# A change to a kernel

A Trainium2 kernel in raw Bass. Each change is traced through the code before it is run; then its result is given, and at the end why.

## The inputs

From the reference program:

~~~python
D_MODEL = 1024
BATCH = 1
SEQ = 512
DEPTH = 1
HEAD_DIM = 64
A_HEADS = 8
A_KV_HEADS = 2
A_WINDOW = 128
B_HEADS = 8
B_KV_GROUPS = 2
CMP_BLOCK = 32
CMP_STRIDE = 16
CMP_HIDDEN = 256
SLC_BLOCK = 64
SLC_TOPK = 16
NSA_WINDOW = 512
NUM_BUCKETS = 32
MAX_DISTANCE = 128
D_FF = 2816
CONV_WIDTH = 3
Q_BLOCK = 128
EPS = 1e-6
NEG = -1e30
BIG = 1e30
A_Q_DIM = A_HEADS * HEAD_DIM
A_KV_DIM = A_KV_HEADS * HEAD_DIM
B_Q_DIM = B_HEADS * HEAD_DIM
B_KV_DIM = B_KV_GROUPS * HEAD_DIM
B_GATE_DIM = 3 * B_HEADS
IN_SPLITS = (A_Q_DIM, A_KV_DIM, A_KV_DIM, B_Q_DIM, B_KV_DIM, B_KV_DIM, B_KV_DIM, B_KV_DIM, B_KV_DIM, B_KV_DIM, B_GATE_DIM, D_MODEL, D_MODEL)
IN_DIM = sum(IN_SPLITS)
IN_OFFSETS = tuple(int(o) for o in np.cumsum(IN_SPLITS)[:-1])
MEM_TOKENS = 256
ROPE_THETA = 10000.0
RMS_EPS = 1e-6
NEG_INF = -1e30
MLA_HEADS = 8
Q_LORA = 256
KV_LORA = 128
MLA_NOPE = 64
MLA_ROPE = 32
MLA_QK = MLA_NOPE + MLA_ROPE
MLA_V = 64
MLA_W = MLA_HEADS * MLA_V
DIFF_HEADS = 4
DIFF_D = 32
def setup_inputs(seed=0):
    out = dict(first_inputs(seed))
    for name, value in second_inputs(seed + 1).items():
        if name != "x":
            out[name + "_2"] = value
    return out
def setup_inputs(seed=0):
    import zlib
    import numpy as np
    out = dict(_drawn_inputs(seed))
    spreads = {}
    factors = {'norm_mix': 8.0,
     'attn_sinks': 8.0,
     'cmp_pos_k': 8.0,
     'norm_ffn': 3.42,
     'conv_b': 6.588,
     'norm_g_2': 8.0,
     'mla_q_norm_g_2': 8.0,
     'mla_kv_norm_g_2': 8.0,
     'mla_qn_g_2': 8.0,
     'mla_kn_g_2': 8.0,
     'diff_qn_g_2': 8.0,
     'diff_kn_g_2': 8.0,
     'diff_lambda_2': 3.683,
     'diff_subln_g_2': 8.0,
     'mem_norm_g_2': 8.0,
     'mem_qn_g_2': 8.0,
     'mem_kn_g_2': 8.0}
    for name, (base, spread) in spreads.items():
        noise = np.random.default_rng([zlib.crc32(name.encode()), seed]).standard_normal(out[name].shape)
        drawn = base * np.exp(spread * noise) if base else spread * noise
        out[name] = __import__('jax').numpy.asarray(drawn.astype(out[name].dtype))
    for name, factor in factors.items():
        out[name] = (out[name] * factor).astype(out[name].dtype)
    return out
~~~

## The kernel

This version passes the check below. Parts that the changes do not touch are left out, as marked.

~~~python
import math
import numpy as np
import concourse.bass as bass
from concourse import mybir
F = mybir.dt.float32
R = mybir.dt.float32r
I32 = mybir.dt.int32
ALU = mybir.AluOpType
ACT = mybir.ActivationFunctionType
AX = mybir.AxisListType
P = 128
SEQ = 512
NT = SEQ // P
# ... lines 14 to 23 left out
EPS = 1e-6
# ... lines 25 to 29 left out
def fills(i):
    return FILL.get(i, []) + TAIL.get(i, [])
# ... lines 32 to 53 left out
for _n, _c in [("g_mix", 8), ("g_ffn", 8), ("g_final", 8), ("g_2", 8), ("g_mem", 8), ("g_q2", 2),
               ("g_kv2", 1), ("subln", 1), ("pos_k", 32), ("pos_v", 32), ("qn_t", 1), ("kn_t", 1), ("conv", 4 * 2 * NF)]:
# ... lines 56 to 65 left out
class Chain:
    def __init__(self, eng, sem):
        self.eng, self.sem, self.n = eng, sem, 0
    def link(self, ins):
        self.n += 1
        ins.then_inc(self.sem, 1)
        self.eng.wait_ge(self.sem, self.n)
def build(nc, t, out):
    from contextlib import ExitStack
    ctx = ExitStack()
    with ctx:
        def sb(name, shape, dt=F):
            return ctx.enter_context(nc.sbuf_tensor(name, shape, dt))
        def sem(name):
            return ctx.enter_context(nc.semaphore(name))
# ... lines 81 to 89 left out
        PB = sb("PB", [P, 7 * SEQ])
        TRI = sb("TRI", [P, SEQ])
        IDN = sb("IDN", [P, P])
        ONE = sb("ONE", [P, P])
        BONE = sb("BONE", [P, P])
# ... lines 95 to 102 left out
        SS = sb("SS", [P, 64])
# ... lines 104 to 107 left out
        PS = ctx.enter_context(nc.psum_tensor("PS", [P, 8, SEQ], F))
# ... lines 109 to 117 left out
        YT, YSQ = PB[:, 5 * SEQ:6 * SEQ], PB[:, 6 * SEQ:7 * SEQ]
        W2 = YT.rearrange("p (w h n) -> p w h n", w=2, h=2)
# ... lines 120 to 129 left out
        def col(name, j=0):
            return CL[:, COL[name] + j:COL[name] + j + 1]
        def row(name, n):
            return RW[:, ROW[name]:ROW[name] + n]
        ld_x = [sem(f"ld_x{j}") for j in range(4)]
        ld_cols, ld_small, ld_mem, ld_bias = sem("ld_cols"), sem("ld_small"), sem("ld_mem"), [sem("ld_bias0"), sem("ld_bias1")]
        ld_oh, ld_tbl, ld_cmp, st_rows, ld_w2 = sem("ld_oh"), sem("ld_tbl"), sem("ld_cmp"), sem("st_rows"), sem("ld_w2")
        raw_loaded = [sem("raw_loaded0"), sem("raw_loaded1")]
        split_hi, split_lo, unit_used = sem("split_hi"), sem("split_lo"), sem("unit_used")
        consts, dve_step, act_step = sem("consts"), sem("dve_step"), sem("act_step")
        n_sq, n_acc, n_tot, n_rin, n_rstd, n_hi, n_lo, scaled = [sem("norm_" + s) for s in
            ("sq", "acc", "tot", "rin", "rstd", "hi", "lo", "scaled")]
        SCALED = dict(proj=0, merge=11, ffn=19, z=19 + 2 * NF)
        ga_done, ga_sig, ua_half, ua_done, ld_xr = [sem(s) for s in ("ga_done", "ga_sig", "ua_half", "ua_done", "ld_xr")]
        spread, mem_sq = sem("spread"), sem("mem_sq")
        mem_hi, mem_lo = sem("mem_hi"), sem("mem_lo")
        mla_sq = sem("mla_sq")
        oh_mm, oh_ev, tbl_ready = sem("oh_mm"), sem("oh_ev"), sem("tbl_ready")
        ang_ready = sem("ang_ready")
        sin_ready = sem("sin_ready")
        proj_hi, proj_out = sem("proj_hi"), sem("proj_out")
        wide = sem("wide")
        late_hi, late_lo = sem("late_hi"), sem("late_lo")
        v_hi, v_lo = sem("v_hi"), sem("v_lo")
        cb_built, cb_hi, cb_lo = sem("cb_built"), sem("cb_hi"), sem("cb_lo")
        gelu_done, gelu_t, gelu_copied, cmp_mm, cmp_hi, cmp_lo = [sem(s) for s in
            ("gelu_done", "gelu_t", "gelu_copied", "cmp_mm", "cmp_hi", "cmp_lo")]
        merge_act, merge_dve = sem("merge_act"), sem("merge_dve")
        x1_done, x2_done = sem("x1_done"), sem("x2_done")
        ffn_act, ffn_dve = sem("ffn_act"), sem("ffn_dve")
        h_tok, h_sq, h_v, h_rin, h_rs, h_nrm, h_tr, h_hi, h_lo = [sem("head_" + s) for s in
            ("tok", "sq", "v", "rin", "rs", "nrm", "tr", "hi", "lo")]
        z_done, lam_sum, lam_exp, vm_hi, vm_lo = [sem(s) for s in ("z_done", "lam_sum", "lam_exp", "vm_hi", "vm_lo")]
        y_out, stored = sem("y_out"), sem("stored")
        diag = sem("diag")
# ... lines 165 to 172 stand in the diff
        WITH_CMP = dict(spans=CAUSAL["spans"] + [(0, 32)] * 4,
                        place=CAUSAL["place"] + [(2, 256 + 32 * q_) for q_ in range(4)], groups=[[1, 4, 5, 6, 7], [0, 2], [3]])
        WINDOW = dict(spans=[(0, 128), (0, 256), (128, 256), (256, 256)],
                      place=[(0, 0), (0, 128), (1, 0), (1, 256)], groups=[[0, 1], [2, 3]])
        MEMORY = dict(spans=[(0, 256)] * 4, place=[(0, 0), (0, 256), (1, 0), (1, 256)], groups=[[0, 1], [2, 3]])
        V_AT = 11
        PT_AB = (14, 18)
        KC = 0
        K_AT = {8: (8, 23), 9: (9, 8), 10: (10, 23)}
        LATE_K = 6
        def key_raw(tile):
            return FX[64 * (tile - 9):64 * (tile - 9) + 64, 5, :]
        CB = (18, 14)
        def turned_slot(name, m):
            if name != "ab":
                return GROUP[name][1][m["n"] % 2]
            return PT_AB[m["i"] % 2] if m["i"] else 18
# ... lines 190 to 198 left out
        for y, (blk, r, g) in enumerate(heads):
            rows = slice(g * DH, g * DH + DH)
            base = dict(qs=part(g, 4 * blk + r), y=y, rows=rows, ytile=4 * blk + r, bank=6 + y % 2, bias=y, h=4 * g + r, scale=DH ** -0.5)
            if blk == 0:
                ab.append(dict(base, kind="bias", ks=[part(w, K_AT[8][g]) for w in (0, 1)], v=[vtok(w, 0) for w in (0, 1)],
                               nkb=4, kb=window_kb, b0=[128, 0, 0, 0], sink=True, first=True, last=True, **WINDOW))
            else:
                for b, tile in ((1, 9), (2, 10)):
                    ab.append(dict(base, kind="bias", ks=[part(w, K_AT[tile][g]) for w in (0, 1)],
                                   v=[vtok(w, b) for w in (0, 1)], nkb=4, kb=causal_kb,
                                   b0=[384 - 128 * q_ for q_ in range(4)], gate=12 * g + 3 * r + b,
                                   first=b == 1, last=b == 2, **(WITH_CMP if b == 1 else CAUSAL)))
# ... lines 211 to 213 left out
        dm = []
        for h in range(4):
            for m in range(2):
# ... lines 217 to 219 left out
                dm.append(dict(kind="bias", h=h, q=[part(w, DQ + h // 2)[rows] for w in (0, 1)],
# ... lines 221 to 224 left out
                               bank=6 + h % 2, first=m == 1, last=m == 1, mode=("hold", "sub")[m], diff=True, **CAUSAL))
        for h in range(4):
# ... lines 227 to 229 left out
            dm.append(dict(kind="bias", b0=[0, 0, 0, 0], h=h, q=[part(w, MQ + h // 2)[rows] for w in (0, 1)],
# ... lines 231 to 233 left out
                           ytile=Y_DM + 2 + h // 2, ztile=6 + h // 2, bank=6 + h % 2, first=True, last=True, **MEMORY))
        dm = [m for n, h in DM_ORDER for m in (dm[2 * h:2 * h + 2] if n == "diff" else dm[8 + h:9 + h])]
        for n, m in enumerate([m for m in dm if m["last"]]):
            m["y"], m["bank"] = n, 6 + n % 2
        mla = []
        for h in range(NH):
            lv = [cat(w, LV, 4).rearrange("p (t n) -> p t n", t=NT) for w in (0, 1)]
            mla.append(dict(kind="bias", q=[part(w, LQ + h)[0:96] for w in (0, 1)],
# ... lines 242 to 245 left out
                            bank=6 + h % 2, first=True, last=True, **CAUSAL))
        for maps in (ab, dm, mla):
            n = ng = nt = 0
            s_bank, t_bank = {}, {}
            for i, m in enumerate(maps):
                m["g0"], m["t0"] = ng, nt
                m["s_free"], m["t_free"] = [], []
                for g, qs in enumerate(m["groups"]):
                    b = m["place"][qs[0]][0]
                    m["s_free"].append(s_bank.get(b))
                    ng += 1
                    s_bank[b] = ("biased", ng)
                    if m.get("mode") != "hold":
                        m["t_free"].append(t_bank.get(b))
                        nt += 1
                        t_bank[b] = nt
                m["g1"], m["t1"] = ng, nt
                m["n0"] = m["t0"] - max(0, i - 8) if maps is ab else m["t0"]
                m["i"], m["prev"] = i, maps[i - 1]
                m["prev2"] = maps[i - 2]["t1"] if i >= 2 else 0
                if m.get("mode") != "hold":
                    n += 1
                m["n"] = n
                if maps is mla or maps is dm and not m.get("diff"):
                    m["yf"] = 1 + len([n for n in maps[:i] if "yf" in n])
                at, m["p"] = 0, []
                for k0, nk in m["spans"]:
                    m["p"].append(at)
                    at += nk
        for m in dm + mla:
            m["pack"] = True
        GROUP = {"ab": (ab, PT_AB), "dm": (dm, PT_DM), "mla": (mla, PT_L)}
        def diff_tile(maps, i):
# ... lines 279 to 285 stand in the diff
            if q >= 4:
                return YT[:, (m["i"] % 2) * P + 32 * (q - 4):(m["i"] % 2) * P + 32 * (q - 3)]
            return prob(m)[:, m["p"][q]:m["p"][q] + m["spans"][q][1]]
        def prob_cmp(m):
            return YT[:, (m["i"] % 2) * P:(m["i"] % 2 + 1) * P]
        def turned_cmp(m):
            return FX[:, 1, (m["i"] % 2) * P:(m["i"] % 2 + 1) * P]
        def v_cmp(q):
            return FX[:, 0, q * P:(q + 1) * P]
        def bias_of(m, q):
            if q >= 4:
                return BCMP[:, m["h"], 56 - 8 * q:88 - 8 * q]
            return bias_row(m)[:, m["b0"][q]:m["b0"][q] + m["spans"][q][1]]
        def bias_row(m):
            if "bias" in m:
                return FX[:, 2 + m["bias"] % 2, :]
            return TRI[:, :]
# ... lines 303 to 308 left out
        HEADS = [
# ... lines 310 to 313 left out
            dict(nt=4, n=416, parts=[(0, 1, 256), (256, 1, 128)], rope=None, kr=True,
                 turn=[(0, 128), (128, 128), (256, 128)], tiles=[*CQ, CKV], rt=R_TWO,
                 gain=[col("g_q2", 0), col("g_q2", 1), col("g_kv2", 0)]),
# ... lines 317 to 363 left out
        def gain_at(name, i, s):
            return col(name, 2 * i + s) if isinstance(i, int) else CL[:, bass.ds(2 * i + (s + COL[name]), 1)]
# ... lines 366 to 370 left out
        def _(sp):
# ... lines 372 to 378 left out
            for c in range(2, UNIT["wout"] + 1):
# ... lines 380 to 384 left out
                elif c < UNIT["ua"]:
                    kind, n = GC[c - UNIT["gc"]]
                    src = w[17 + n] if kind == "cmp" else w[25 + 3 * n]
                elif c < UNIT["merge"]:
                    n = 27 + 6 * (c - UNIT["ua"])
                    dst, src = halves, w[n:n + 4:3, :, 0:512].rearrange("u p c -> p u c")
                elif c < UNIT["wout"]:
# ... lines 392 to 404 left out
            for c in range(UNIT["tok2"] // 2 * 2, NU):
# ... lines 406 to 409 left out
                elif UNIT["zq"] <= c < UNIT["wout2"]:
# ... lines 411 to 415 left out
        def _(pool):
            pool.memset(IDN[:, :], 0.0)
            pool.memset(TRI[:, :], 0.0)
            pool.memset(BONE[:, :], 0.0)
            pool.memset(ONE[:, :], 1.0).then_inc(consts, 1)
            pool.wait_ge(consts, 1)
            pool.affine_select(out=IDN[:, :], in_=IDN[:, :], compare_op=ALU.not_equal, fill=1.0, base=0,
# ... lines 423 to 426 left out
            pool.memset(BONE[0:64, 0:64], 1.0).then_inc(consts, 1)
            pool.wait_ge(consts, 3)
            pool.memset(BONE[64:128, 64:128], 1.0).then_inc(consts, 1)
# ... lines 430 to 436 left out
        def _(act):
# ... lines 438 to 447 left out
            def norm_tile(k, i, s, done=None):
# ... lines 449 to 452 left out
                if done is not None:
# ... lines 454 to 458 left out
            def norm_root(n, *bufs):
                act.wait_ge(n_rin, n)
                for b in bufs:
                    ins = act.activation(b, b, ACT.Sqrt)
# ... lines 463 to 468 left out
            for kt in range(KT):
                if kt % 2 == 0:
                    act.wait_ge(ld_x[kt // 2], 16)
                act.activation(HHI[:, kt, :], X[:, kt, :], ACT.Copy, scale=col("g_mix", kt)).then_inc(n_hi, 1)
# ... lines 473 to 537 left out
            ins.then_inc(v_hi, 1)
            blocks_high(1)
            def gate_a(n):
                act.wait_ge(ga_done, n + 1)
                act.activation(X[:, n, :], X[:, n, :], ACT.Tanh, scale=0.5).then_inc(ga_sig, 1)
            u = UNIT["gc"]
            for c in range(len(AHEAD)):
                stream(u + c + 2)
                if c == 0:
                    act.wait_ge(spread, 16 * 11)
                    bias_load(0)
                    bias_load(1)
                for h in (2 * c, 2 * c + 1):
                    act.dma_start(BCMP[:, h, :], bias_c[h]).then_inc(ld_cmp, 16)
            def attention(name):
                maps, pts = GROUP[name]
                A = ATT[name]
# ... lines 555 to 562 stand in the diff
                            act.wait_ge(A["pv"], m["n"] - 2)
                        if name == "ab" and i - 1 == 0:
                            used(gc_unit("cmp", 3))
                        if name == "ab" and i - 1 == 1:
                            act.wait_ge(A["pv"], 1)
                        if name == "ab" and i - 1 == 2:
                            used(gc_unit("cmp", 7))
                        pt = turned_slot(name, m)
                        for g, qs in enumerate(m["groups"]):
                            act.wait_ge(A["turned"], m["t0"] + g + 1)
                            for q in [q for q in qs if q <= 4]:
                                for to, src in turned_aps(m, pt, q, 0):
                                    ins = act.activation(to, src, ACT.Copy)
                            ins.then_inc(A["p_hi"], 1)
                    if name == "ab" and i == LAST_CMP + 2:
                        act.wait_ge(gelu_t, 1)
                        act.activation(FX[:, 7, :], PS[:, 2, :], ACT.Copy).then_inc(gelu_copied, 1)
# ... lines 580 to 592 left out
                    if i + 1 < len(maps):
# ... lines 594 to 601 left out
                        if m.get("sink"):
# ... lines 603 to 605 left out
                        if "bias" in m and m["last"] and m["bias"] + 1 < 16 and m["bias"] >= 1:
# ... lines 607 to 618 left out
                    if name == "ab" and UA_FILL.get(i - 1, 0) % 2:
# ... lines 620 to 622 left out
                    if tile is not None:
                        act.wait_ge(dm_y, tile + 1)
                        act.activation(hi(Y_DM + tile), YT, ACT.Copy).then_inc(dm_hi, 1)
                    if 0 <= i - 2 < len(maps) and maps[i - 2]["last"]:
# ... lines 627 to 629 left out
                        if name == "ab":
                            act.activation(yt[rows, :], PS[rows, m["bank"], :], ACT.Copy).then_inc(A["y_hi"], 1)
                        elif m.get("diff"):
                            if m["h"] == 2:
                                act.wait_ge(dm_lo, 1)
                            act.activation(YT[rows, :], PS[rows, m["bank"], :], ACT.Copy).then_inc(A["y_hi"], 1)
                            if m["h"] % 2:
                                act.wait_ge(A["y_hi"], m["y"] + 1)
                                act.activation(YSQ, YT, ACT.Square).then_inc(dm_sq, 1)
                        else:
                            act.wait_ge(A["y_f"], m["yf"])
                            act.activation(yt[rows, :], PS[rows, m["bank"], :], ACT.Copy).then_inc(A["y_hi"], 1)
# ... lines 642 to 658 left out
            def memory_high():
                used(UNIT["down"] + 21)
                for kt in range(KT):
                    act.activation(mem_part[0][:, kt, :], memx[:, 256 * kt:256 * kt + 256], ACT.Copy,
                                   scale=col("g_mem", kt)).then_inc(mem_hi, 1)
# ... lines 664 to 722 left out
            def head_root(k):
                act.wait_ge(h_rin, k + 1)
                n = 64 if k < 4 else 16
                act.activation(SS[:, 0:n], SS[:, 0:n], ACT.Sqrt).then_inc(h_rs, 1)
            def head_hi(k):
                h = HEADS[k]
                act.wait_ge(h_tr, k + 1)
                for j, tile in enumerate(h["tiles"]):
                    w = h["turn"][0][1]
                    if h.get("memk"):
                        ins = act.activation(hi(tile), PS[:, 4, :], ACT.Copy, scale=h["gain"][j])
                    elif "gain" in h:
# ... lines 735 to 739 left out
            def mla_squares(k):
# ... lines 741 to 744 left out
                for tk in range(NT):
                    if kpart:
                        act.activation(MLA_SQ[:, tk, :, 64:96], KR[:, tk, None, :].broadcast_to([P, 4, 32]), ACT.Square)
# ... lines 748 to 808 left out
            act.wait_ge(k_mm, 1)
# ... lines 810 to 812 left out
            act.wait_ge(k_mm, 2)
# ... lines 814 to 824 left out
            attention("dm")
# ... lines 826 to 840 left out
        def _(dve):
            chain = Chain(dve, dve_step)
            link = chain.link
            def norm_tile(k, i, s):
# ... lines 845 to 848 left out
                for m in range(per):
# ... lines 850 to 853 left out
                    dve.tensor_tensor(ACC[m], ACC[m], SQ[n % 2], ALU.add).then_inc(n_acc, 1)
            def mean_inverse(dst, src):
                link(dve.tensor_scalar(dst, src, 1.0 / D, EPS, ALU.mult, ALU.add))
                return dve.reciprocal(dst, dst)
            def scale(bank):
                dve.tensor_tensor(PS[:, bank, :], PS[:, bank, :], RSTD, ALU.mult).then_inc(scaled, 1)
# ... lines 860 to 868 left out
            for kt in range(KT):
                dve.wait_ge(n_hi, kt + 1)
                dve.scalar_tensor_tensor(out=HLO[:, kt, :], in0=X[:, kt, :], scalar=col("g_mix", kt),
                                         in1=HHI[:, kt, :].bitcast(F), op0=ALU.mult, op1=ALU.subtract).then_inc(n_lo, 1)
            weight_low(1)
            for kt in range(KT):
# ... lines 875 to 877 left out
                dve.tensor_tensor(ACC[0], ACC[0], SQ[kt % 2], ALU.add).then_inc(n_acc, 1)
# ... lines 879 to 911 left out
            def blocks(w):
                for g in range(2):
                    rows = slice(64 * g, 64 * g + 64)
                    for par in range(2):
# ... lines 916 to 918 left out
                        ins = dve.tensor_tensor(cb[64 * par:64 * par + 64, :, g, 0:N_CMP], src,
                                                pos[:, :, None].broadcast_to([64, 16, N_CMP]), ALU.add)
# ... lines 921 to 942 left out
            def biased(A, m):
                pr = prob(m)
                if m["i"] and m["prev"].get("mode") == "sub":
# ... lines 946 to 948 left out
                if m.get("cmp") is not None and m["bias"] == 8:
# ... lines 950 to 953 left out
                for g, qs in enumerate(m["groups"]):
                    dve.wait_ge(A["scores"], m["g0"] + g + 1)
                    for q in qs:
                        (b, o), (_, nk) = m["place"][q], m["spans"][q]
                        init = NSINK[:, m["h"]:m["h"] + 1] if m.get("sink") else 3e38
                        ins = dve.tensor_tensor_reduce(prob_of(m, q), PS[:, b, o:o + nk], bias_of(m, q), -m["scale"], init,
                                                       ALU.add, ALU.min, stat(m, NMAX)[:, q:q + 1])
                    ins.then_inc(A["biased"], 1)
            def normed(A, m):
                pr = prob(m)
                dve.wait_ge(A["exped"], m["i"] + 1)
                if m.get("sink"):
                    link(dve.tensor_tensor(stat(m, SUM), stat(m, SUM), stat(m, SINK), ALU.add))
                link(dve.reciprocal(stat(m, WT), stat(m, SUM)))
# ... lines 968 to 976 left out
                if m.get("mode") == "sub":
                    link(dve.tensor_tensor(stat(m, WT), stat(m, WT), LAM[:, 0:1].broadcast_to([P, NT]), ALU.mult))
                for qs in m["groups"][:2] if "ks" in m else m["groups"]:
                    for q in qs:
                        if q >= 4:
                            if q == 4:
                                p4 = prob_cmp(m).rearrange("p (q c) -> p q c", q=NT)
                                ins = dve.tensor_tensor(p4, p4, c4[:, :, None].broadcast_to([P, NT, 32]), ALU.mult)
# ... lines 985 to 987 left out
                        if m.get("mode") == "sub":
                            o = PB[:, (1 - m["i"] % 2) * 1280:(2 - m["i"] % 2) * 1280][:, m["p"][q]:m["p"][q] + m["spans"][q][1]]
                            ins = dve.scalar_tensor_tensor(out=ap, in0=ap, scalar=w, in1=o, op0=ALU.mult, op1=ALU.add)
                        else:
                            ins = dve.tensor_scalar(ap, ap, w, None, ALU.mult)
                    if m.get("mode") != "hold":
                        ins.then_inc(A["normed"], 1)
                if m.get("mode") == "hold":
                    link(ins)
            def attention(name):
                maps, pts = GROUP[name]
                A = ATT[name]
                for i in range(-1, len(maps) + (2 if name == "ab" else 3)):
                    steps = [(biased, i + 1), (normed, i)]
                    for f, j in (steps[::-1] if name == "dm" else steps):
                        if 0 <= j < len(maps):
                            f(A, maps[j])
                    if name == "ab" and i == LAST_CMP + 3:
                        dve.wait_ge(cmp_hi, 1)
                        for g in range(2):
                            rows, kc = slice(64 * g, 64 * g + 64), slice(KC + 32 * g, KC + 32 * g + 32)
                            for half in (slice(0, 64), slice(64, 128)):
                                low_from_psum(lo(22)[half, kc], hi(22)[rows, kc], PS[rows, 2, 64 * g:64 * g + 32])
                        for q in range(NT):
                            ins = dve.tensor_copy(v_cmp(q)[32 * q:32 * q + 32, :], PS[0:32, 2, P:2 * P])
# ... lines 1013 to 1021 stand in the diff
                        m = maps[i - 3]
                        rows = m["rows"]
                        dve.wait_ge(A["y_hi"], m["y"] + 1)
                        low_from_psum(lo(m["ytile"])[rows, :], hi(m["ytile"])[rows, :], PS[rows, m["bank"], :]).then_inc(A["y_lo"], 1)
                    if 0 <= i - 1 < len(maps) and maps[i - 1].get("mode") != "hold":
                        m = maps[i - 1]
                        pt = turned_slot(name, m)
                        for g, qs in enumerate(m["groups"]):
                            dve.wait_ge(A["p_hi"], m["t0"] + g + 1)
                            for q in [q for q in qs if q < 4]:
                                for (to_lo, src), (to_hi, _) in zip(turned_aps(m, pt, q, 1), turned_aps(m, pt, q, 0)):
                                    ins = low_from_psum(to_lo, to_hi, src)
                            ins.then_inc(A["p_lo"], 1)
                    if name == "ab":
                        for kind, n in fills(i - 1):
                            if kind == "ga":
# ... lines 1038 to 1047 left out
                    if name == "ab" and i - 1 in UA_FILL:
# ... lines 1049 to 1052 left out
                            dve.wait_ge(ua_half, n // 2 + 1)
                        dve.wait_ge(ga_sig, n + 1)
                        dve.scalar_tensor_tensor(out=X[:, n, :], in0=X[:, n, :], scalar=1.0, in1=PS[:, ua_bank(n), :],
                                                 op0=ALU.add, op1=ALU.mult).then_inc(ua_done, 1)
                    if tile is not None:
                        dve.wait_ge(dm_hi, tile + 1)
                        low_from_psum(lo(Y_DM + tile), hi(Y_DM + tile), YT).then_inc(dm_lo, 1)
                    if 0 <= i - 2 < len(maps) and maps[i - 2]["last"]:
                        m = maps[i - 2]
                        rows, yh, yl = m["rows"], hi(m["ytile"]), lo(m["ytile"])
                        ps = PS[rows, m["bank"], :]
                        if name == "ab":
                            dve.wait_ge(A["y_hi"], m["y"] + 1)
                            low_from_psum(yl[rows, :], yh[rows, :], ps).then_inc(A["y_lo"], 1)
                        elif not m.get("diff"):
                            dve.wait_ge(A["pv"], m["n"])
                            dve.tensor_tensor(ps, ps, FX[rows, m["ztile"], :], ALU.mult).then_inc(A["y_f"], 1)
# ... lines 1070 to 1078 stand in the diff
                ang = COS[:, :, 0:16]
                link(dve.tensor_tensor(ang, KR[:, :, 0:1].broadcast_to([P, NT, 16]),
                                       row("inv", 16)[:, None, :].broadcast_to([P, NT, 16]), ALU.mult))
                magic = 1.5 * 2.0 ** 23
                c1, c2, c3 = 6.28125, float(np.float32(2 * math.pi - 6.28125)), 0.0
                c3 = 2 * math.pi - c1 - c2
                for n, dst, shift in ((1, COS, 0.25), (2, SIN, 0.0)):
                    turns, r = KR[:, :, 16:32], dst[:, :, 16:32]
                    link(dve.tensor_scalar(turns, ang, 1.0 / (2 * math.pi), shift, ALU.mult, ALU.add))
                    link(dve.tensor_scalar(turns, turns, magic, magic, ALU.add, ALU.subtract))
                    link(dve.scalar_tensor_tensor(out=r, in0=turns, scalar=-c1, in1=ang, op0=ALU.mult, op1=ALU.add))
                    for c in (c2, c3):
                        link(dve.scalar_tensor_tensor(out=r, in0=turns, scalar=-c, in1=r, op0=ALU.mult, op1=ALU.add))
                    link(dve.tensor_scalar(r, r, shift * 2 * math.pi, 3.1415925, ALU.add, ALU.min))
                    link(dve.tensor_scalar(r, r, -3.1415925, None, ALU.max))
                    if n == 2:
                        dve.memset(SS[:, :], 1.0).then_inc(ang_ready, 1)
            for j in range(4):
# ... lines 1097 to 1112 left out
                for e in range(2):
                    dve.wait_ge(merge_dve, 6 * j + 1 + e)
                    dve.scalar_tensor_tensor(out=FX[:, 4 + 2 * e + s, :], in0=X[:, 2 * j + e, :], scalar=0.5,
                                             in1=FX[:, 4 + 2 * e + s, :], op0=ALU.mult, op1=ALU.add).then_inc(merge_dve, 1)
# ... lines 1117 to 1120 left out
            def memory_low():
                for kt in range(KT):
                    dve.wait_ge(mem_hi, kt + 1)
                    dve.scalar_tensor_tensor(out=mem_part[1][:, kt, :], in0=memx[:, 256 * kt:256 * kt + 256],
                                             scalar=col("g_mem", kt), in1=mem_part[0][:, kt, :].bitcast(F),
                                             op0=ALU.mult, op1=ALU.subtract).then_inc(mem_lo, 1)
            def residual(name, per, done, k=None):
                def one(i):
                    for s in range(2):
# ... lines 1130 to 1133 left out
                        dve.tensor_tensor(x, PS[:, s, :], x, ALU.add).then_inc(done, 1)
                        if k is not None:
# ... lines 1136 to 1146 left out
            def ffn(i):
                for s in range(2):
# ... lines 1149 to 1152 left out
                    for tap in (1, 0):
                        for e in range(2):
# ... lines 1155 to 1162 left out
                            dve.scalar_tensor_tensor(out=y, in0=PS[:, 2 * e + s, 0:SEQ - sh], scalar=cv[:, tap:tap + 1],
                                                     in1=y, op0=ALU.mult, op1=ALU.add).then_inc(ffn_dve, 1)
# ... lines 1165 to 1185 left out
            def head_norm(k):
# ... lines 1187 to 1193 left out
                for o, g, w in h["parts"]:
                    ss = SS[:, at:at + nt * g]
# ... lines 1196 to 1201 left out
                    link(dve.tensor_reduce(ss, src, AX.X, ALU.add))
                    flat = SS[:, at:at + nt * g]
                    link(dve.tensor_scalar(flat, flat, 1.0 / w, EPS, ALU.mult, ALU.add))
                    groups.append((at, o, g, w))
                    at += nt * g
                dve.reciprocal(SS[:, 0:at], SS[:, 0:at]).then_inc(h_rin, 1)
# ... lines 1208 to 1210 left out
                for a0, o, g, w in groups:
                    for tk in range(nt):
                        v = tok[:, tk, o:o + g * w].rearrange("p (g w) -> p g w", g=g)
                        r = SS[:, a0 + tk * g:a0 + (tk + 1) * g]
                        ins = dve.tensor_tensor(v, v, r[:, :, None].broadcast_to([P, g, w]), ALU.mult)
                    link(ins)
                if h["rope"] is not None:
                    o, g, w, f = h["rope"]
                    for tk in range(nt):
# ... lines 1220 to 1222 left out
                        for e in range(2):
                            half = slice(8 * e, 8 * e + 8)
                            dve.tensor_tensor(a[:, half], v[:, half], TURN_C[:, e, tk, None, :].broadcast_to([P, 8, 32]), ALU.mult)
                        for e in range(2):
                            half = slice(8 * e, 8 * e + 8)
                            for x, y in ((0, 16), (16, 0)):
                                ins = dve.tensor_tensor(b[:, half, x:x + 16], v[:, half, y:y + 16],
                                                        TURN_S[:, e, tk, None, x:x + 16].broadcast_to([P, 8, 16]), ALU.mult)
                    link(ins)
                    for tk in range(nt):
# ... lines 1233 to 1235 left out
                        ins = dve.tensor_tensor(v, a, b, ALU.add)
# ... lines 1237 to 1242 left out
                link(dve.memset(SS[:, at:at + 1], 1.0) if at < 64 else dve.memset(LAM[:, 3:4], 1.0))
                dve.nop().then_inc(h_nrm, 1)
            def head_lo(k):
                h = HEADS[k]
                dve.wait_ge(h_hi, k + 1)
                for j, tile in enumerate(h["tiles"]):
# ... lines 1249 to 1252 left out
                    elif "gain_t" in h:
# ... lines 1254 to 1259 left out
            def mla_norm(k):
                h = HEADS[k]
                tok = TOK[:, 0:1536].rearrange("p (t h e) -> p t h e", t=NT, h=4)
                r = SS[:, 0:16].rearrange("p (t h) -> p t h", t=NT)
                dve.wait_ge(mla_sq, k - 3)
                link(dve.tensor_reduce(r, MLA_SQ, AX.X, ALU.add))
                link(dve.tensor_scalar(SS[:, 0:16], SS[:, 0:16], 1.0 / 96, EPS, ALU.mult, ALU.add))
                dve.reciprocal(SS[:, 0:16], SS[:, 0:16]).then_inc(h_rin, 1)
# ... lines 1268 to 1271 left out
                for tk in range(NT):
                    rt = r[:, tk, :, None]
                    if h["kpart"]:
                        dve.tensor_tensor(tok[:, tk, :, 64:96], KR[:, tk, None, :].broadcast_to([P, 4, 32]),
                                          rt.broadcast_to([P, 4, 32]), ALU.mult)
                    dve.tensor_tensor(tok[:, tk, :, 0:w], token_psum(h["kpart"], tk).rearrange("p (h e) -> p h e", h=4),
                                      rt.broadcast_to([P, 4, w]), ALU.mult).then_inc(h_tok, 1)
# ... lines 1279 to 1284 left out
                link(dve.tensor_tensor(v, v, g[:, None, None, :].broadcast_to([P, NT, 4, 32]), ALU.mult))
                for half in range(2):
                    two = slice(2 * half, 2 * half + 2)
                    v = tok[:, two, :, 64:96]
                    dve.tensor_tensor(MLA_ROT[:, 0], v, COS[:, two, None, :].broadcast_to([P, 2, 4, 32]), ALU.mult)
                    for x, y in ((0, 16), (16, 0)):
                        ins = dve.tensor_tensor(MLA_ROT[:, 1, :, :, x:x + 16], v[:, :, :, y:y + 16],
                                                SIN[:, two, None, x:x + 16].broadcast_to([P, 2, 4, 16]), ALU.mult)
                    link(ins)
                    ins = dve.tensor_tensor(v, MLA_ROT[:, 0], MLA_ROT[:, 1], ALU.add)
# ... lines 1295 to 1297 left out
            def x_final():
                for c in range(KT):
                    dve.scalar_tensor_tensor(out=X[:, c, :], in0=X[:, c, :], scalar=col("g_final", c), in1=FX[:, 7, :],
                                             op0=ALU.mult, op1=ALU.mult)
            def turn_tables():
                for e, g in enumerate(("dqn", "dkn")):
                    gain = row(g, 32)
                    dve.tensor_tensor(TURN_C[:, e], COS[:, :, :], gain[:, None, :].broadcast_to([P, NT, 32]), ALU.mult)
                    for x, y in ((0, 16), (16, 0)):
                        ins = dve.tensor_tensor(TURN_S[:, e, :, x:x + 16], SIN[:, :, x:x + 16],
                                                gain[:, None, y:y + 16].broadcast_to([P, NT, 16]), ALU.mult)
                link(ins)
            def z_scale(z, bank):
                dve.wait_ge(unit_used, UNIT["zq"] + ZQ.index(f"z{z}") + 1)
                dve.tensor_tensor(FX[:, z, :], PS[:, bank, :], RSTD, ALU.mult).then_inc(scaled, 1)
            for n, name in enumerate(("mkn", "mqn")):
                for half in range(2):
                    dve.tensor_copy(YT[:, P * n + 64 * half:P * n + 64 * half + 64], row(name, 64))
            dve.wait_ge(n_rstd, 3)
            for a, o in ((ACC[0], 0), (ACC[1], R_TWO)):
                ins = dve.tensor_tensor(a.rearrange("p (t c) -> p t c", t=NT), IDN[:, None, :].broadcast_to([P, NT, P]),
                                        RT[:, o:o + NT, None].broadcast_to([P, NT, P]), ALU.mult)
# ... lines 1320 to 1339 left out
            dve.tensor_reduce(LAM[:, 0:2], prod, AX.X, ALU.add).then_inc(lam_sum, 1)
# ... lines 1341 to 1351 left out
            link(dve.tensor_scalar(LAM[:, 0:1], LAM[:, 0:1], -LAM_INIT, None, ALU.add))
            dve.wait_ge(h_tr, 8)
            attention("dm")
# ... lines 1355 to 1361 left out
        def _(pe):
            def three(dst, a, b, first, last, **kw):
                pe.matmul(dst, a[0], b[0], start=first, stop=False, **kw)
                pe.matmul(dst, a[0], b[1], start=False, stop=False, **kw)
                return pe.matmul(dst, a[1], b[0], start=False, stop=last, **kw)
# ... lines 1367 to 1371 left out
            def unit_T(c, bank, acts, n=0, i=0, subs=range(8), first=True, last=True, norm=None, tile_ready={}):
                arrive(c, n, i)
                subs = list(subs)
                for j in subs:
                    if j in tile_ready:
                        pe.wait_ge(*tile_ready[j])
                    if norm is not None:
                        pe.wait_ge(n_lo, 8 * norm + j + 1)
                    ins = three(PS[:, bank, :], weight(c, j), acts(j), first and j == subs[0], last and j == subs[-1])
# ... lines 1381 to 1407 left out
            def unit_tok(c, n, toks, acts, banks, first, last, kts=2, pitch=None, inc=True, free=None):
                arrive(c)
                for tk in toks:
                    if free is not None:
                        pe.wait_ge(h_tok, min(free + tk + 1, free + HEADS[HEAD_AT[free]]["nt"]))
                    for j in range(kts):
                        a = acts(c, j)
                        a = (a[0][:, tk * P:(tk + 1) * P], a[1][:, tk * P:(tk + 1) * P])
                        ins = three(PS[:, banks + tk, 0:n], a, weight(c, j, n, pitch or n), first and j == 0, last and j == kts - 1)
# ... lines 1417 to 1447 left out
            def compressed(step):
                if step == LAST_CMP + 1:
                    pe.wait_ge(gelu_done, 1)
                    for j in range(4):
                        ins = pe.transpose(PS[:, 2, j * P:(j + 1) * P], FX[:, 6, j * P:(j + 1) * P], IDN[:, :])
# ... lines 1453 to 1464 left out
            def scores(A, m):
                if "qs" in m and m["i"] in (10, 11):
                    pe.wait_ge(late_lo, m["i"] - 9)
                for g, qs in enumerate(m["groups"]):
# ... lines 1469 to 1471 left out
                    elif m.get("sink"):
# ... lines 1473 to 1485 left out
            def turn(A, m):
                pr = prob(m)
                for g, qs in enumerate(m["groups"]):
# ... lines 1489 to 1494 left out
                    elif "bias" in m:
                        pe.wait_ge(ga_done, 1 if m.get("sink") else 8)
                    for q in qs:
                        if q >= 4:
                            if q == 4:
                                ins = pe.transpose(PS[:, 5, 256:384], prob_cmp(m), IDN[:, :])
                            continue
                        (b, o), (k0, nk) = m["place"][q], m["spans"][q]
                        for j in range(nk // P):
                            p0 = m["p"][q] + j * P
                            ins = pe.transpose(PS[:, 3 + b, o + j * P:o + (j + 1) * P], pr[:, p0:p0 + P], IDN[:, :])
                    ins.then_inc(A["turned"], 1)
            def values(name, A, m, pts):
                pe.wait_ge(A["p_lo"], m["t1"])
                y = m["y"]
                if m["first"] and y >= 2:
                    if name != "dm":
                        pe.wait_ge(A["y_lo"], y - 1)
                    else:
# ... lines 1514 to 1521 stand in the diff
                    pe.wait_ge(ua_done, y - 8)
                pt = turned_slot(name, m)
                for kb in range(m["nkb"]):
                    q0, q1 = m["kb"](kb)
                    ins = three(PS[:, m["bank"], q0:q1], [m["v"][w](kb) for w in (0, 1)],
                                [turned_block(m, pt, kb, w) for w in (0, 1)],
                                m["first"] and kb == 0, m["last"] and kb == m["nkb"] - 1, skip_group_check=True)
                for q in range(NT if "cmp" in m else 0):
                    ins = pe.matmul(PS[:, m["bank"], q * P:(q + 1) * P], v_cmp(q), turned_cmp(m),
                                    start=False, stop=False, skip_group_check=True)
                ins.then_inc(A["pv"], 1)
            def attention(name):
                maps, pts = GROUP[name]
                A = ATT[name]
                for i in range(-2, len(maps) + 2):
                    if name == "dm" and i == 0:
                        pe.wait_ge(h_lo, 8)
                    if name == "dm" and i == 1:
                        pe.wait_ge(z_done, 8)
                    if name == "mla" and i == 0:
                        pe.wait_ge(ATT["dm"]["y_lo"], 4)
                        pe.wait_ge(dm_lo, 2)
                    if name == "ab" and i + 2 == 8:
                        pe.wait_ge(cmp_lo, 1)
                    if 0 <= i + 2 < len(maps):
                        scores(A, maps[i + 2])
                    if name == "ab":
                        filler(A, i)
                    if 0 <= i < len(maps) and maps[i].get("mode") != "hold":
                        turn(A, maps[i])
                    if name == "ab":
                        up_a(A, i)
                    if name == "ab":
                        for u in FILL.get(i, []):
                            gc(*u)
                    if name == "ab" and i in (LAST_CMP + 1, LAST_CMP + 2):
                        compressed(i)
# ... lines 1559 to 1566 stand in the diff
                        for u in TAIL.get(i, []):
                            gc(*u)
                    if name == "ab" and i == len(maps):
                        gate_b(0, 1)
            def gate_b(j, e):
                unit_T(UNIT["merge"] + 3 * j + e, 4 * (j % 2) + e, H).then_inc(unit_used, 1)
            def up_a(A, i):
                if i in UA_FILL:
                    n = UA_FILL[i]
                    c = UNIT["ua"] + n // 2
                    if n == 7:
                        pe.wait_ge(A["biased"], ab[-1]["g1"])
                    else:
                        pe.wait_ge(A["y_lo"], 8 + n)
                    half = 4 * (n % 2)
                    unit_T(c, ua_bank(n), lambda j: (hi(j - half), lo(j - half)),
# ... lines 1583 to 1643 left out
            def head_turn(k):
# ... lines 1645 to 1648 left out
                for tk in range(h["nt"]):
                    for j, (o, w) in enumerate(h["turn"]):
                        dst = PS[0:w, 4, (2 * j + tk) * P:(2 * j + tk + 1) * P] if h.get("memk") \
                            else PS[0:w, 4 + j, tk * P:(tk + 1) * P]
                        ins = pe.transpose(dst, TOK[:, tk * h["n"] + o:tk * h["n"] + o + w], IDN[:, :])
# ... lines 1654 to 1667 left out
            for n in range(2):
                ins = pe.matmul(PS[:, 5, 10 + n:11 + n], YT[:, P * n:P * n + P], IDN[:, 0:1], start=True, stop=True)
            ins.then_inc(n_tot, 1)
            cq = lambda c_, j: (hi(CQ[j]), lo(CQ[j]))
            def key_part(k, banks):
# ... lines 1673 to 1678 left out
                ins.then_inc(k_mm, 1)
# ... lines 1680 to 1715 left out
            unit_T(UNIT["zq"] + 8, 2, H).then_inc(unit_used, 1)
            arrive(UNIT["zq"] + 10)
            pe.wait_ge(h_tok, tiles_before(5) + 2)
            key_part(6, 2)
            pe.wait_ge(h_tok, tiles_before(5) + 4)
            unit_T(UNIT["zq"] + 9, 3, H).then_inc(unit_used, 1)
            head_turn(5)
            pe.wait_ge(h_tok, tiles_before(6) + 4)
            key_part(7, 2)
            head_turn(6)
            head_turn(7)
            pe.wait_ge(h_tok, tiles_before(7) + 4)
            pe.wait_ge(scaled, SCALED["z"] + 8)
            pe.wait_ge(h_lo, 4)
            attention("dm")
            def value_part():
# ... lines 1732 to 1737 stand in the diff
                    ins = three(PS[:, (3, 4, 5, 2)[tk], :], a, (WHI[:, c % 2, 512:1024], WLO[:, c % 2, 512:1024]), True, True)
                ins.then_inc(unit_used, 1)
            value_part()
            pe.wait_ge(vm_lo, 4)
            attention("mla")
            yo = lambda j: (hi(LQ + j), lo(LQ + j)) if j < 4 else (hi(Y_DM + j - 4), lo(Y_DM + j - 4))
            dense("wout2", yo, y_out, [4, 5, 6, 7, 0, 1, 2, 3],
                  {4: (ATT["mla"]["biased"], mla[-1]["g1"]), 0: (ATT["mla"]["y_lo"], 4), 2: (ATT["mla"]["y_lo"], 6),
                   3: (ATT["mla"]["y_lo"], 8)})
    return nc
def _t5_bucket(dist):
    dist = np.maximum(dist, 0)
    d = np.maximum(dist, 1).astype(np.float32)
    large = 16 + (np.log(d / np.float32(16)) / np.float32(math.log(8.0)) * np.float32(16)).astype(np.int32)
    return np.where(dist < 16, dist, np.minimum(large, NBUCKET - 1))
def _onehot():
# ... lines 1754 to 1832 left out
~~~

## The check

Each version is built for the chip and then run in the instruction-level simulator with its race detector on. The run must end, and the outputs must be finite and agree with the reference within bounds. A version can fail by a data race, a semaphore race, a deadlock, NaN or inf, wrong values, a read of memory that it has not written, or a refusal by the build. The simulator fills memory that was never written with NaN and refuses most reads of bytes that still belong to an earlier tile. The race detector takes semaphore waits and drains, with what follows from them, as order. Queue order serves between TensorE's matmuls and transposes, except in the row-tile case below; on another engine it does not order a compute instruction's write after an earlier compute instruction's read, whatever the distance. It also counts as data races, when nothing orders them, two engines on one PSUM bank and 32-partition quadrant, reads included; two matmuls from different row tiles of one tiling mode into one bank and quadrant; and two Pool instructions in which different Q7 cores both read or both write the same 16 partitions, the cores being counted from each operand's start partition. A wait on an engine's compute instruction covers its earlier compute instructions. Most reads of SBUF or PSUM bytes last written under another tensor's name are refused, padding included.

## Change 1, to the kernel above

~~~diff
--- before.py
+++ after.py
@@ -165,8 +165,8 @@
         ATT = {g: {s: sem(f"{g}_{s}") for s in
                    ("scores", "biased", "exped", "normed", "turned", "p_hi", "p_lo", "pv", "y_f", "y_hi", "y_lo")}
                for g in ("ab", "dm", "mla")}
-        dm_sq, dm_tot, dm_rin, dm_rstd, dm_y, dm_hi, dm_lo, k_mm = [sem(s) for s in
-            ("dm_sq", "dm_tot", "dm_rin", "dm_rstd", "dm_y", "dm_hi", "dm_lo", "k_mm")]
+        dm_sq, dm_tot, dm_rin, dm_rstd, dm_spread, dm_read, dm_y, dm_hi, dm_lo, k_mm = [sem(s) for s in
+            ("dm_sq", "dm_tot", "dm_rin", "dm_rstd", "dm_spread", "dm_read", "dm_y", "dm_hi", "dm_lo", "k_mm")]
         DM_ORDER = [("mem", 0), ("diff", 0), ("diff", 1), ("mem", 1), ("diff", 2), ("diff", 3), ("mem", 2), ("mem", 3)]
         CAUSAL = dict(spans=[(0, 128), (0, 256), (0, 384), (0, 512)], place=[(0, 0), (2, 0), (0, 128), (1, 0)],
                       groups=[[1], [0, 2], [3]])
@@ -279,7 +279,7 @@
             if 0 <= i < len(maps) and maps[i].get("diff") and maps[i]["last"] and maps[i]["h"] % 2:
                 return maps[i]["h"] // 2
             return None
-        DIFF_BANK = [m["bank"] for m in dm if m.get("diff") and m["last"] and m["h"] % 2]
+        DIFF_BANK = [6, 5]
         def prob(m):
             return PB[:, (m["i"] % 2) * 1280:(m["i"] % 2 + 1) * 1280]
         def prob_of(m, q):
@@ -555,8 +555,9 @@
                 for i in range(-1, len(maps) + (3 if name == "dm" else 2)):
                     tile = diff_tile(maps, i - 4)
                     if tile is not None:
-                        act.wait_ge(dm_rin, 2 * tile + 2)
-                        act.activation(YSQ, YSQ, ACT.Sqrt).then_inc(dm_rstd, 1)
+                        act.wait_ge(dm_rin, tile + 1)
+                        act.activation(YSQ.rearrange("p (g e) -> p g e", g=8), SS[:, 0:8, None].broadcast_to([P, 8, 64]),
+                                       ACT.Sqrt).then_inc(dm_rstd, 1)
                     if 0 <= i - 1 < len(maps) and maps[i - 1].get("mode") != "hold":
                         m = maps[i - 1]
                         if m["n"] > 2:
@@ -1013,9 +1014,10 @@
                         ins.then_inc(cmp_lo, 1)
                     tile = diff_tile(maps, i - 4)
                     if tile is not None:
-                        dve.wait_ge(dm_rstd, tile + 1)
-                        link(dve.scalar_tensor_tensor(out=YT, in0=YT, scalar=col("subln"), in1=YSQ,
-                                                      op0=ALU.mult, op1=ALU.mult))
+                        dve.wait_ge(dm_spread, tile + 1)
+                        dve.scalar_tensor_tensor(out=YT, in0=YT, scalar=col("subln"), in1=PS[:, DIFF_BANK[tile], :],
+                                                 op0=ALU.mult, op1=ALU.mult).then_inc(dm_read, 1)
+                        dve.wait_ge(dm_read, tile + 1)
                         dve.scalar_tensor_tensor(out=YT, in0=YT, scalar=1.0 - LAM_INIT, in1=FX[:, 4 + tile, :],
                                                  op0=ALU.mult, op1=ALU.mult).then_inc(dm_y, 1)
                     if 0 <= i - 3 < len(maps) and "yf" in maps[i - 3]:
@@ -1070,9 +1072,8 @@
                     if diff_tile(maps, i - 3) is not None:
                         tile = diff_tile(maps, i - 3)
                         dve.wait_ge(dm_tot, tile + 1)
-                        dve.tensor_scalar(YSQ, PS[:, DIFF_BANK[tile], :], 1.0 / 64, EPS, ALU.mult, ALU.add).then_inc(dm_rin, 1)
-                        dve.wait_ge(dm_rin, 2 * tile + 1)
-                        dve.reciprocal(YSQ, YSQ).then_inc(dm_rin, 1)
+                        link(dve.tensor_scalar(SS[:, 0:8], PS[:, DIFF_BANK[tile], 0:8], 1.0 / 64, EPS, ALU.mult, ALU.add))
+                        dve.reciprocal(SS[:, 0:8], SS[:, 0:8]).then_inc(dm_rin, 1)
             attention("ab")
             def rope_angles():
                 link(dve.tensor_copy(KR[:, :, 0], POS[:, :]))
@@ -1514,8 +1515,8 @@
                         before = [n for n in dm if n["last"]][y - 2]
                         if not before.get("diff"):
                             pe.wait_ge(A["y_lo"], before["yf"])
-                        elif before["h"] % 2:
-                            pe.wait_ge(dm_rin, 2 * (before["h"] // 2) + 1)
+                        elif before["h"] % 2 and m["bank"] == DIFF_BANK[before["h"] // 2]:
+                            pe.wait_ge(dm_read, before["h"] // 2 + 1)
                         else:
                             pe.wait_ge(A["y_hi"], y - 1)
                 if m["first"] and name == "ab" and y > 8:
@@ -1559,8 +1560,17 @@
                     if diff_tile(maps, i - 3) is not None:
                         tile = diff_tile(maps, i - 3)
                         pe.wait_ge(dm_sq, tile + 1)
-                        pe.matmul(PS[:, DIFF_BANK[tile], :], BONE[:, :], YSQ, start=True, stop=True,
-                                  skip_group_check=True).then_inc(dm_tot, 1)
+                        for tk in range(NT):
+                            ins = pe.matmul(PS[:, DIFF_BANK[tile], 2 * tk:2 * tk + 2], YSQ[:, tk * P:(tk + 1) * P], BONE[:, 0:P:64],
+                                            start=True, stop=True, skip_group_check=True)
+                        ins.then_inc(dm_tot, 1)
+                    if diff_tile(maps, i - 4) is not None:
+                        tile = diff_tile(maps, i - 4)
+                        pe.wait_ge(dm_rstd, tile + 1)
+                        for tk in range(NT):
+                            ins = pe.matmul(PS[:, DIFF_BANK[tile], tk * P:(tk + 1) * P], YSQ[:, tk * P:(tk + 1) * P],
+                                            IDN[:, :], start=True, stop=True, skip_group_check=True)
+                        ins.then_inc(dm_spread, 1)
                     if 0 <= i - 1 < len(maps) and maps[i - 1].get("mode") != "hold":
                         values(name, A, maps[i - 1], pts)
                     if name == "ab":
@@ -1732,6 +1742,8 @@
                 c = UNIT["zq"] + 10
                 pe.wait_ge(ATT["dm"]["p_lo"], dm[-1]["t1"])
                 for tk in range(NT):
+                    if tk == 2:
+                        pe.wait_ge(dm_read, 2)
                     if tk == 3:
                         pe.wait_ge(ATT["dm"]["biased"], dm[-1]["g1"])
                     a = (hi(CKV)[:, tk * P:(tk + 1) * P], lo(CKV)[:, tk * P:(tk + 1) * P])
~~~

### Trace

1. The hunks, in order.
 - Semaphores: `dm_spread` and `dm_read` are added.
 - `DIFF_BANK` becomes `[6, 5]`.
 - ACT: the root now reads `SS[:, 0:8]`, broadcast into `YSQ`; its wait becomes `dm_rin >= tile + 1`.
 - DVE tile step: waits `dm_spread`, reads PSUM `DIFF_BANK[tile]`, increments `dm_read`, waits on it, then does the second multiply.
 - DVE mean/inverse: now on `SS[:, 0:8]`, with one `dm_rin` per tile.
 - PE `values`: the bank-reuse wait is `dm_read`, or `y_hi` when the banks differ.
 - PE loop: four N=2 statistic matmuls at `i-3`, and four spreading matmuls at `i-4`.
 - `value_part`: `dm_read >= 2` before `tk == 2`.

2. The dm maps by hand. `DM_ORDER` gives indices 0 mem0; 1,2 diff0; 3,4 diff1; 5 mem1; 6,7 diff2; 8,9 diff3; 10 mem2; 11 mem3, so `len(maps)` is 12. The `last` maps get y 0..7 and banks 6,7,6,7,6,7,6,7. `diff_tile` is 0 at map 4 (y 2, bank 6) and 1 at map 9 (y 5, bank 7). The statistic runs at i=7 and 12, the spread at i=8 and 13. PE runs to `len(maps)+2` exclusive, so 13 is its last trip and tile 1 is reached. ACT and DVE run to 14.

3. Are the values right? `YSQ` after Square is [feature, token]. With `lhsT = YSQ[:, tk*P:(tk+1)*P]` and rhs `BONE[:, 0:P:64]` (columns 0 and 64, the ones of partitions 0-63 and 64-127), the output is [token, 2] at columns 2tk, 2tk+1. Eight columns fill over four trips, which matches `0:8`. DVE forms 1/(mean+eps). ACT writes `YSQ[token, 64*(2*tk+g)+e]`, so the block at `tk*P` is [token, feature 64g+e]. Multiplying by `IDN` gives [feature, token] at columns `tk*P`, the layout of `YT`. The 1/64 and EPS are kept, and subln and `1.0 - LAM_INIT` follow as before.

4. Are the operands legal? `YSQ`, `BONE` and `IDN` come from `sb` with default float32, so both matmul operands agree. A spread output is 128 columns in one bank. The DVE multiply has a single PSUM tensor input, `in1`. The ACT input is a broadcast like that of `KR[:, tk, None, :]`. Each matmul is its own group with start and stop; a later `start` clears only written-bits and leaves data, as the Trainium skill's PSUM page states, so the eight columns and four blocks survive.

5. `YSQ` hazards. ACT Square increments `dm_sq`; PE reads after it and increments `dm_tot` on the last matmul; DVE waits `dm_tot`, then increments `dm_rin`; ACT waits `dm_rin` before overwriting. That closes the write after PE's read. PE's spread waits `dm_rstd`. Could ACT's Square for tile 1 overwrite while spread 0 reads? ACT waits `dm_y >= 1` at i=8, and DVE reaches `dm_y` only after `dm_spread >= 1`, so that order holds.

6. `SS[:, 0:8]`: who else has these bytes? Printed users are the `memset` in `rope_angles`, the head norms and their `mean`-type sums before dm, and DVE waits `h_tr >= 8` before `attention("dm")`, which follows all eight heads. Inside, `link(dve.tensor_scalar(SS...))` orders the write before the reciprocal, and ACT reads after `dm_rin`. Tile 1's write comes after DVE's own `dm_spread >= 1`, itself after ACT's `dm_rstd`. The definition of `stat` is left out; no printed line puts it in `SS`.

7. Bank 6, tile 0. PE values(4) runs at i=5; ACT copies the bank at i=6, then squares; the statistic at i=7 waits `dm_sq`. DVE reads columns 0:8, and the spread at i=8 comes after it through `dm_rin` and `dm_rstd`. In the same trip values(7), y 4, bank 6, has `before` = diff1, odd, with bank equal to `DIFF_BANK[0]`, so it waits `dm_read >= 1`, incremented by the very instruction that reads the bank. No PSUM conflict remains there.

8. Bank 5, tile 1. Turned maps use bank `3 + b`. CAUSAL has b=2, so map 9's transposes land in bank 5 at i=9; ACT and DVE read them at i=10. PE's values(9) waits `p_lo >= t1` before i=12, and `p_lo` follows `p_hi`. Maps 10 and 11 are MEMORY with b in {0,1}, hence banks 3 and 4. The statistic at i=12 meets a quiet bank. Afterwards `value_part` writes banks 3,4,5,2; `tk == 2` is bank 5 and waits `dm_read >= 2`.

9. Bank 7 without its old wait. mem3 (y 7) has `before` = diff3, odd, bank 7 != 5, so it falls to `y_hi >= 6`. ACT increments `y_hi` in y order once per last map, so six covers y 5's copy out of bank 7. The statistic no longer touches that bank, so nothing else needs waiting for. For y 6, `before` is diff2, even, with `y_hi >= 5` as formerly.

10. `YT`: the second multiply reads what the first wrote. `.then_inc(dm_read, 1)` followed by `dve.wait_ge(dm_read, tile + 1)` stands in for the link; values 1 and 2, one incrementer. ACT's `YT` writes precede through `dm_rstd` and `dm_spread`.

11. Is there a cycle at i=8? DVE does normed(8), biased(9), then waits `dm_spread`. PE first does scores(10), which needs biased(9), already issued ahead of the wait; biased(9) needs scores(9) from PE i=7. Turn(8) is skipped as a hold. PE then needs `dm_rstd`; ACT's root is its first work in i=8 and needs `dm_rin` from the end of DVE's i=7. That needs `dm_tot` from PE i=7, after turn(7), which needs normed(7), first on DVE in i=7. ACT's i=7 needs `y_f` of map 5, issued by DVE ahead of the mean. No edge points back.

12. And at i=12, 13? PE's statistic at 12 needs ACT's Square at i=11; values(11) needs `p_lo(11)`, which DVE does before its `dm_tot` wait. At 13 PE waits `dm_rstd >= 2`, ACT waits `dm_rin >= 2` from the end of DVE's i=12, and DVE waits `dm_spread >= 2`. All thresholds are met by exactly two increments, and the old `2 * tile` counts have gone from every printed use.

13. Weighing: no printed line leaves a fault. The riskiest new access is the use of bank 5 for tile 1, closed on one side by `pe.wait_ge(A["p_lo"], m["t1"])` and on the other by `pe.wait_ge(dm_read, 2)`. What stays open is only where `stat` lives. The forecast is that the version should pass.

Verdict before the run: it passes the check (chance of passing: 87 in 100).

### Result

The version passed the check. It also gave the right result on a Trainium2 chip.

## Why change 1 passed

A near version failed with a data race:

~~~text
PsumBankConflict: PSUM bank conflict (core 0): PE WRITE(PS) and the earlier Activation READ(PS) both use PSUM bank 5, partitions 0-31, and nothing orders them: the earlier instruction is Activation instruction #861 and engine PE is only synchronized with Activation instructions through #860.
Prior Instruction I-1866 : ACT Activation wait:S[dm_turned]>=11 out=[dt.float32r@HHI_set+1408:[[4096, 128], [384, 2], [1, 128]]] in=[dt.float32@PS_set+2560:[[4096, 128], [1, 256]], 0, 1, 0] func=ActivationFunctionType.Copy  update:S[dm_p_hi]++1
[cut]
~~~

From that version to this one (the hunks that bear on the fault; 5 others are left out):

~~~diff
--- before.py
+++ after.py
@@ -280,6 +280,5 @@
                 return maps[i]["h"] // 2
             return None
-        DIFF_SUMS = PS[:, 5, 256:264]
-        DIFF_RSTD = PS[:, 2:6:3, 256:512]
+        DIFF_BANK = [6, 5]
         def prob(m):
             return PB[:, (m["i"] % 2) * 1280:(m["i"] % 2 + 1) * 1280]
@@ -1517,4 +1516,6 @@
                         if not before.get("diff"):
                             pe.wait_ge(A["y_lo"], before["yf"])
+                        elif before["h"] % 2 and m["bank"] == DIFF_BANK[before["h"] // 2]:
+                            pe.wait_ge(dm_read, before["h"] // 2 + 1)
                         else:
                             pe.wait_ge(A["y_hi"], y - 1)
@@ -1568,5 +1569,5 @@
                         pe.wait_ge(dm_rstd, tile + 1)
                         for tk in range(NT):
-                            ins = pe.matmul(DIFF_RSTD[:, tk // 2, tk % 2 * P:(tk % 2 + 1) * P], YSQ[:, tk * P:(tk + 1) * P],
+                            ins = pe.matmul(PS[:, DIFF_BANK[tile], tk * P:(tk + 1) * P], YSQ[:, tk * P:(tk + 1) * P],
                                             IDN[:, :], start=True, stop=True, skip_group_check=True)
                         ins.then_inc(dm_spread, 1)
~~~

The weak place is tile 0's spread. It runs at i=8, ahead of `values` for map 7, while ACT may still be copying map 7's transposed probabilities out of bank 5.

`DIFF_BANK = [6, 5]` keeps that spread in bank 6, whose head output is already copied out. `pe.wait_ge(dm_read, before["h"] // 2 + 1)` then holds back the next `values` write to bank 6 until DVE has read the spread. Tile 1 may use bank 5 because maps 10 and 11 transpose only into banks 3 and 4.

The near version put each spread in `DIFF_RSTD = PS[:, 2:6:3, 256:512]`, that is half in bank 2 and half in bank 5. Its message shows an ACT Copy reading bank 5 at `PS_set+2560`, 256 columns, after `dm_turned>=11`. That is map 7's first group. PE had only waited for `dm_rstd`, so #860 is likely the Sqrt and the PE write likely the spread at `tk` 2.

Columns 256:512 and 0:256 do not overlap, yet they conflict. The check and the Trainium skill's PSUM page both go by bank and 32-partition quadrant.

The trace in hindsight. The forecast was right. Step 7 decided it: tile 0 lies in bank 6, and map 7's `values`, y 4, waits `dm_read >= 1`. Step 8 closed the other half: map 9 is the last to transpose into bank 5, its copies end before i=12, and `tk == 2` waits `dm_read >= 2`. Recounting `dm_turned` gives 11 for map 7's first group, so the near version's conflict falls at i=8, where step 7 has only bank 6 in use for the tile. Step 6 rested on the left-out definition of `stat`; the result settles that `SS[:, 0:8]` does no harm. The absence of a cycle, steps 11 and 12, is settled too.

To carry over. When a matmul result is moved into a borrowed PSUM bank inside a pipelined loop, list every engine still reading that bank in the same trip, whatever its columns, and find the wait that covers each reader.
